# A change to a kernel

A Trainium2 kernel in raw Bass. Each change is traced through the code before it is run; then its result is given, and at the end why.

## The inputs

From the reference program:

~~~python
D_MODEL = 1024
BATCH = 1
SEQ = 512
DEPTH = 2
CHUNK = 64
Q_BLOCK = 128
N_A_LAYERS = DEPTH // 2
N_B_LAYERS = DEPTH - N_A_LAYERS
CONV_WIDTH = 31
D_FF = 4 * D_MODEL
N_HEADS = 8
QK_NOPE_DIM = 128
QK_ROPE_DIM = 64
QK_HEAD_DIM = QK_NOPE_DIM + QK_ROPE_DIM
V_HEAD_DIM = 128
Q_LORA_RANK = 384
KV_LORA_RANK = 256
ROPE_BASE = 10000.0
RMS_EPS = 1e-6
LN_EPS = 1e-5
DEPTH_2 = 1
DN_HEADS = 4
DN_HEAD_DIM = 128
DN_WIDTH = DN_HEADS * DN_HEAD_DIM
DN_QKV_WIDTH = 3 * DN_WIDTH
DN_CONV = 4
DN_CHUNK = 64
SWA_HEADS = 8
SWA_KV_HEADS = 2
SWA_HEAD_DIM = 64
SWA_GROUP = SWA_HEADS // SWA_KV_HEADS
SWA_WIDTH = SWA_HEADS * SWA_HEAD_DIM
SWA_KV_WIDTH = SWA_KV_HEADS * SWA_HEAD_DIM
WINDOW = 128
SWA_BLOCK = 128
REL_BUCKETS = 32
REL_MAX_DIST = 128
N_BRANCHES = 2
D_FF_2 = ((8 * D_MODEL // 3 + 255) // 256) * 256
D_IN = DN_QKV_WIDTH + DN_WIDTH + 2 * DN_HEADS + SWA_WIDTH + 2 * SWA_KV_WIDTH + N_BRANCHES * D_MODEL
EPS = 1e-6
_drawn_inputs = setup_inputs
def setup_inputs(seed=0):
    out = dict(first_inputs(seed))
    for name, value in second_inputs(seed + 1).items():
        if name != "x":
            out[name + "_2"] = value
    return out
def setup_inputs(seed=0):
    import zlib
    import numpy as np
    out = dict(_drawn_inputs(seed))
    spreads = {}
    factors = {'conv_b_pw1': 2.763,
     'conv_ln_b': 2.687,
     'mla_q_norm_g': 3.72,
     'attn_norm_2': 8.0,
     'dn_out_norm_2': 8.0,
     'swa_q_norm_2': 8.0,
     'swa_k_norm_2': 8.0,
     'swa_sinks_2': 200.0,
     'rel_bias_2': 23.291,
     'ffn_norm_2': 7.877}
    for name, (base, spread) in spreads.items():
        noise = np.random.default_rng([zlib.crc32(name.encode()), seed]).standard_normal(out[name].shape)
        drawn = base * np.exp(spread * noise) if base else spread * noise
        out[name] = __import__('jax').numpy.asarray(drawn.astype(out[name].dtype))
    for name, factor in factors.items():
        out[name] = (out[name] * factor).astype(out[name].dtype)
    return out
~~~

## The kernel

This version passes the check below. Parts that the changes do not touch are left out, as marked.

~~~python
import math
from contextlib import ExitStack
import concourse.bass as bass
from concourse import mybir
from concourse.alu_op_type import AluOpType as ALU
F32 = mybir.dt.float32
F32R = mybir.dt.float32r
ACT = mybir.ActivationFunctionType
AX_X = mybir.AxisListType.X
P = 128
SEQ = 512
TT = SEQ // P
# ... lines 13 to 72 left out
MIX0, FFN0, MIX1, FFN1, OUT = range(5)
# ... lines 74 to 100 left out
def build(nc, A, out):
    ctx = ExitStack()
    with ctx:
# ... lines 104 to 111 left out
        xh = sb("xh", [P, DT, SEQ], F32R)
# ... lines 113 to 124 left out
        ps = ctx.enter_context(nc.psum_tensor("ps", [P, 8, SEQ], F32))
# ... lines 126 to 204 left out
        pair_free = [sem("pair_free_even"), sem("pair_free_odd")]
# ... lines 206 to 208 left out
        dve_step, act_step = sem("dve_step"), sem("act_step")
# ... lines 210 to 229 left out
        rotated, roped = sem("rotated"), sem("roped")
# ... lines 231 to 273 left out
        def pre_norms(i):
            first = (("ffn_pre", 0, xh, xl), ("kv_in", 0, xh, xl), ("ffn_pre", DT, xh, xl), ("attn_norm", 0, hh, hl),
                     ("ffn_norm", 0, xh, xl))[i]
            sets = [(first, pre_hi, pre_lo, 2 * DT * i)]
            if i == FFN0:
# ... lines 279 to 407 left out
        def _(act):
# ... lines 409 to 445 left out
            def boundary(i):
# ... lines 447 to 493 left out
                if i == FFN0:
# ... lines 495 to 499 left out
                if i == FFN0:
# ... lines 501 to 524 left out
            split_heads("mix0_pre", lambda j: xh[:, j, :], 4)
            first_weights(1, 0)
            split_heads("mix0_pre", lambda j: xh[:, j, :], 2, 4)
            first_weights(1, 1).then_inc(hi_ready, 1)
            split_heads("mix0_pre", lambda j: xh[:, j, :], 2, 6)
# ... lines 530 to 631 left out
            pre_root_of(FFN0)
# ... lines 633 to 638 left out
            split_heads("kv", lambda j: xh[:, j, :], 2)
            head(c0 + 4)
            emptied(act, c0 + 2)
            for m in range(4):
# ... lines 643 to 645 left out
                if m == 2:
                    square("q", E[:, 5, :], 2)
                    root("q", Q_LORA, eps_rms)
                    split_heads("q", lambda j: xh[:, 2 + j, :], 3)
# ... lines 650 to 694 left out
            split_heads("attn2", lambda j: xh[:, j, :], 4)
            head(START["sv_ba"])
            split_heads("attn2", lambda j: xh[:, j, :], 4, 4)
# ... lines 698 to 866 left out
            for m in range(4):
# ... lines 868 to 872 left out
                act.activation(xh[:, 2 * m:2 * m + 2, :], ps[:, pair(c):pair(c) + 2, :], ACT.Copy).then_inc(merged_hi, 1)
# ... lines 874 to 925 left out
        def _(dve):
# ... lines 927 to 951 left out
            def boundary(i, full, evacuate):
# ... lines 953 to 1023 left out
                if i == FFN0:
# ... lines 1025 to 1039 left out
                if i == FFN0:
# ... lines 1041 to 1068 left out
            norm_split("mix0_pre", lambda j: resid[:, j, :], lambda j: vec("mix_pre", j),
                       lambda j: xh[:, j, :], lambda j: xl[:, j, :], between=between_splits)
# ... lines 1071 to 1250 left out
            dve.wait_ge(pre_root, FFN0 + 1)
# ... lines 1252 to 1254 left out
            norm_split("kv", lambda j: E[:, j, :], lambda j: vec("kv_norm", j), lambda j: xh[:, j, :],
                       lambda j: xl[:, j, :], 2)
            normed_pair(START["latent"] + 2, E[:, 4:6, :])
            norm_split("q", lambda j: E[:, 3 + j, :], lambda j: vec("q_norm", j), lambda j: xh[:, 2 + j, :],
# ... lines 1259 to 1319 left out
            norm_split("attn2", lambda j: resid[:, j, :], lambda j: vec("attn_norm", j),
                       lambda j: xh[:, j, :], lambda j: xl[:, j, :],
# ... lines 1322 to 1548 left out
            for m in range(4):
# ... lines 1550 to 1557 left out
                dve.tensor_tensor(xl[:, 2 * m:2 * m + 2, :], term, xh[:, 2 * m:2 * m + 2, :],
# ... lines 1559 to 1615 left out
                    multiplied(dve, c)
                    dve.tensor_tensor(gate, gate, root, ALU.mult)
                    dve.tensor_tensor(scaled_value, value, root, ALU.mult).then_inc(gate_scaled, 1)
                    dve.wait_ge(gate_ready, DT + k0 + j + 1)
                    dve.tensor_tensor(value, scaled_value, gate, ALU.mult).then_inc(hidden_raw, 1)
                    dve.wait_ge(hidden_hi, k0 + j + 1)
                    dve.tensor_tensor(in_form(c, hl[:, j, :]), value, in_form(c, hh[:, j, :]),
                                      ALU.subtract).then_inc(pair_free[c % 2], 1)
                for m in range(4):
                    add_output(c0 + n + m, m)
        @block.tensor
        def _(pe):
            def stats(stage, weights=ones, tiles=None):
                n, base = SQUARES[stage], SQUARES0[stage]
                tiles = tiles or range(n)
                if ROOTS_BEFORE[stage] and tiles[0] == 0:
                    pe.wait_ge(root_ready, ROOTS_BEFORE[stage])
                for j in tiles:
                    pe.wait_ge(squares_ready, base + j + 1)
                    pe.matmul(ps[:, STAT_BANKS[stage][0], :], weights, SQ[:, (base + j) % 2, :], start=j == 0,
                              stop=j == n - 1).then_inc(squares_summed, 1)
            def start_chunk(c, h=0):
                pe.wait_ge(lo_ready, h * 2 + (c + 1))
                if c >= 2:
                    pe.wait_ge(pair_free[c % 2], h + c // 2)
            def passes(hi, lo, whi_, wlo_):
                return ((whi_, hi), (whi_, lo), (wlo_, hi))
            def project(c, hi, lo, h=0, k_tiles=DT, k0=0, need=None, second=None, second_need=None,
                        paired=True, midway=None, hooks={}, start=True):
                if start:
                    start_chunk(c, h)
                p = c % 2
                order = ([(n, k) for k in range(k_tiles) for n in range(2)] if need and paired else
                         [(n, k) for n in range(2) for k in range(k_tiles)])
                for n, k in order:
                    if midway and (n, k) == (1, 0):
                        midway()
                    if (n, k) in hooks:
                        hooks[(n, k)]()
                    if n and second:
                        hi, lo = second
                    if need and n == 0:
                        need(k)
                    if second_need and n == 1:
                        second_need(k)
                    w = slice(k * 2 * P + n * P, k * 2 * P + (n + 1) * P)
                    for q, (wt, xt) in enumerate(passes(hi, lo, whi, wlo)):
                        ins = pe.matmul(ps[:, 2 * p + n, :], wt[:, p, w], xt[:, k0 + k, :],
                                        start=k == 0 and q == 0, stop=k == k_tiles - 1 and q == 2)
                ins.then_inc(chunk_done, 1)
            def project_half(c, half, hi, lo, need=None, second=None, second_need=None, midway=None):
                if half == 0:
                    start_chunk(c)
                p = c % 2
                order = ([(n, k) for k in range(DT) for n in range(2)] if need and not second else
                         [(n, k) for n in range(2) for k in range(DT)])
                for n, k in order:
                    if midway and (n, k) == midway[0]:
                        midway[1]()
                    if n and second:
                        hi, lo = second
                    if need and n == 0:
                        need(k)
                    if second_need and n == 1:
                        second_need(k)
                    w = slice(k * 2 * P + n * P, k * 2 * P + (n + 1) * P)
                    for q, (wt, xt) in enumerate(passes(hi, lo, whi, wlo)):
                        ins = pe.matmul(half_bank(c, half)[:, n, :], wt[:, p, w], xt[:, k, TOK[half]],
                                        start=(n, k, q) == (0, 0, 0), stop=(n, k, q) == (1, DT - 1, 2))
                if half:
                    ins.then_inc(chunk_done, 1)
                elif c in LAST or c + 1 in LAST:
                    ins.then_inc(half_done, 1)
            def post_sums(i, half, parts):
                for s in parts:
                    if s == 0:
                        pe.wait_ge(post_added, 3 * i + 3)
                    else:
                        pe.wait_ge(post_sq, 8 * i + 4 + 2 * half + (s + 1) // 2)
                    ins = pe.matmul(POST[half], ones, presum[:, TOK[half]] if s == 0 else sq_half[:, s - 1, :],
# ... lines 1696 to 1701 stand in the diff
                def need(s, half):
                    _, _, lo_sem, base = sets[s]
                    return lambda k: pe.wait_ge(lo_sem, base + DT * half + k + 1)
                project_half(last - 1, 0, hi, lo)
                project_half(last, 0, hi, lo, midway=((1, 0), lambda: post_sums(i, 0, (0,))))
                project_half(last - 1, 1, hi, lo, midway=((1, 0), lambda: post_sums(i, 0, (3, 4))))
                project_half(last, 1, hi, lo, midway=((1, 4), lambda: post_sums(i, 1, (0, 1, 2))))
# ... lines 1709 to 1714 stand in the diff
                    project_half(last + 1, half, hi, lo, need=need(0, half),
                                 midway=((0, 4), lambda: post_sums(i, 1, (3, 4))) if half == 0 else None)
                    project_half(last + 2, half, hi, lo, second=sets[1][0][2:] if two else None,
                                 second_need=need(1, half) if two else None,
                                 midway=((1, 4 if two else 0), pre_sums) if half else None)
            def operand(name):
                return lambda k: pe.wait_ge(split_done, SPLIT0[name] + k + 1)
            def project_tokens(c, k_tiles, n_out, need=None, hooks={}):
                start_chunk(c)
                p = c % 2
                per_bank = 2
                for t in range(TT):
                    dst = ps[:, 2 * p + t // per_bank, (t % per_bank) * n_out:(t % per_bank + 1) * n_out]
                    if t in hooks:
                        hooks[t]()
                    for k in range(k_tiles):
                        if need and t == 0:
                            need(k)
                        for q, (xt, wt) in enumerate(((xh, whi), (xh, wlo), (xl, whi))):
                            ins = pe.matmul(dst, xt[:, k, t * P:(t + 1) * P], wt[:, p, k * n_out:(k + 1) * n_out],
                                            start=k == 0 and q == 0, stop=k == k_tiles - 1 and q == 2)
                ins.then_inc(chunk_done, 1)
            pe.wait_ge(ones_loaded, 16)
            pe.wait_ge(squares_added, 1)
            pe.matmul(ps[:, SUMS, :], ones, Y[:, 0, :], start=True, stop=True).then_inc(squares_summed, DT)
            c0 = START["pw1"]
            ready = operand("mix0_pre")
            def first_need(k):
                if k == 0:
                    pe.wait_ge(first_lo, 1)
                if k == DT // 2:
                    pe.wait_ge(lo_ready, 1)
                ready(k)
            project(c0, xh, xl, need=first_need, start=False)
            def taps(j, h=0, more=0):
                at = j % 2
                pe.wait_ge(diag_ready, h * 2 + (j + 1))
                gated(pe, j, h)
                if 2 * h + j >= 2:
                    pe.wait_ge(conv_ready, 2 * h + j - 1)
                weights = [(k, diag[at][k]) for k in range(PE_TAPS)]
                weights += [(PE_TAPS + POOL_TAPS + i, last_diag[i]) for i in range(more)]
                for n, (k, w) in enumerate(weights):
                    ins = pe.matmul(ps[:, TAP_BANK[at], :], w, shifted(k, j, h), start=n == 0,
                                    stop=n == len(weights) - 1)
                ins.then_inc(pe_taps_done, 1)
            def shift_sums():
                for j in range(SHIFT_TILES):
                    pe.wait_ge(conv_ready, j + 1)
                    ins = pe.matmul(ps[:, SHIFT, :], ones, Y[:, j, :], start=j == 0, stop=j == SHIFT_TILES - 1)
                ins.then_inc(shift_summed, 1)
            for j in range(DT - 1):
                project(c0 + 1 + j, xh, xl, hooks={(0, 4): lambda: taps(j % 2, j // 2),
                                                   (1, 2): shift_sums if j == DT - 2 else lambda: None})
            taps(1, DT // 2 - 1, LAST_TAPS)
            pe.wait_ge(pair_free[1], DT // 2)
            def rest_sum(j):
                if j < DT - 1:
                    pe.wait_ge(tile_shifted, j + 1)
                else:
                    pe.wait_ge(last_shifted, 1)
                return pe.matmul(ps[:, REST_MEAN, :], ones, Y[:, j, :], start=j == 0, stop=j == DT - 1)
            def rest_square(j):
                at = SQUARES0["ln"] + j
                pe.wait_ge(squares_ready, at + 1)
                pe.matmul(ps[:, SUMS, :], ones, SQ[:, at % 2, :], start=j == 0, stop=j == DT - 1).then_inc(squares_summed, 1)
            for j in range(DT - 2):
                rest_sum(j)
            pe.wait_ge(conv_ready, DT - 1)
            for j in range(DT - 2):
                rest_square(j)
            rest_sum(DT - 2)
            rest_square(DT - 2)
            rest_sum(DT - 1).then_inc(rest_summed, 1)
            rest_square(DT - 1)
            c0 = START["pw2"]
            project(c0, hh, hl, need=operand("ln"))
            def distance_bias():
                pe.wait_ge(rows_loaded, 64)
                pe.wait_ge(rel_ones, 1)
                pe.wait_ge(onehot_loaded, 16)
                pe.matmul(ps[0:SW_H, 6, 0:RELW], small[0:BUCKETS + 1, COLS["rel"][0]:COLS["rel"][1]], onehot, start=True,
                          stop=True).then_inc(rel_summed, 1)
            project(c0 + 1, hh, hl, hooks={(0, 2): distance_bias})
            boundary(MIX0, hh, hl)
            def ffn(layer):
                c0 = START[f"ffn_{layer}"]
                def block_of(b, first=0, n=8):
                    for j in range(first, 4):
                        project(c0 + j, xh, xl, b * 4)
                    for j in range(4, n):
                        project(c0 + j, hh, hl, b * 4, need=(lambda k: pe.wait_ge(
                            hidden_ready, b * 4 + (16 * layer + k // 2 + 1)) if k % 2 == 0 else None)
                            if j == 4 else None)
                block_of(0, 2)
                with pe.Fori(1, FF_BLOCKS - 1) as b:
                    block_of(b)
                block_of(FF_BLOCKS - 1, 0, 6)
                boundary(2 * layer + 1, hh, hl)
            ffn(0)
            c = START["latent"]
            stats("kv")
            project(c + 2, hh, hl)
            emptied(pe, c + 1)
            pe.wait_ge(tables_loaded, 16)
            pe.matmul(ps[:, 6, :], rotate, E[:, 2, :], start=True, stop=True).then_inc(rotated, 1)
            for m in range(4):
# ... lines 1822 to 1827 stand in the diff
                if r == 0:
# ... lines 1829 to 1834 stand in the diff
                          start=True, stop=True).then_inc(rotated, 1)
            for m in range(4):
                project_tokens(START["uv"] + m, 2, 256)
            for m in range(2):
                emptied(pe, START["wo"] - 1 - m)
            pe.wait_ge(roped, 5)
            pe.wait_ge(root_ready, STAGE_NO["q"] + 1)
            pe.wait_ge(root_read, READS0["q"] + 3)
            def attend(n_keys, group, name, score, values):
                def scores(it):
                    if it >= 4:
                        pe.wait_ge(probs_scaled, it - 3)
                    score(it, ps[:, SCORE[it % 4], :]).then_inc(scores_ready, 1)
                def turn(it):
                    pe.wait_ge(probs_scaled, it + 1)
                    if it >= 2:
                        pe.wait_ge(probs_back, it - 1)
                    for j in range(n_keys(it) // P):
                        ins = pe.transpose(ps[:, TURN[it % 2], j * P:(j + 1) * P], NT[:, it % 2, j * P:(j + 1) * P],
                                           ident)
                    ins.then_inc(probs_turned, 1)
                def times_values(it):
                    blocks = n_keys(it) // P
                    pe.wait_ge(probs_back, it + 1)
                    g = it // group
                    if it % group == 0 and g >= 2:
                        pe.wait_ge(split_done, SPLIT0[name] + g - 1)
                    dst, lhs = values(it, ps[:, OUTPUT[g % 2], :])
                    for j in range(blocks):
                        ins = pe.matmul(dst, lhs(j), SQ[:, it % 2, j * P:(j + 1) * P], start=j == 0,
                                        stop=j == blocks - 1)
                    ins.then_inc(pv_done, 1)
                for it in range(3):
                    scores(it)
                for it in range(32):
                    if it + 3 < 32:
                        scores(it + 3)
                    turn(it)
                    if it > 0:
                        times_values(it - 1)
                times_values(31)
            def mla_score(n, bank):
                h, i = n // 4, n % 4
                q, nk = slice(i * P, (i + 1) * P), (i + 1) * P
                pe.matmul(bank[:, 0:nk], Y[:, h, q], Z[:, h, 0:nk], start=True, stop=False)
                return pe.matmul(bank[:, 0:nk], E[:, h // 2, q], E[:, 4 + h % 2, 0:nk], start=False, stop=True)
            attend(lambda n: (n % 4 + 1) * P, 4, "heads", mla_score,
                   lambda n, bank: (bank[:, (n % 4) * P:(n % 4 + 1) * P],
                                    lambda j: V[:, j, (n // 4) * P:(n // 4 + 1) * P]))
            project(START["wo"], hh, hl, need=operand("heads"), paired=False)
            project(START["wo"] + 1, hh, hl)
            boundary(MIX1, hh, hl)
            ffn(1)
            def unit_scores(u):
                j, i = u // 4, u % 4
                if u >= 2:
                    pe.wait_ge(probs_scaled, UNIT0 + u - 1)
                keys = slice(max(i - 1, 0) * P, (i + 1) * P)
                for h in range(2):
                    ins = pe.matmul(ps[:, UNIT_SCORE[u % 2], h * 2 * P:h * 2 * P + unit_keys(u)],
                                    Y[:, j, i * P:(i + 1) * P], Y[:, 4 + 2 * (j // 2) + h, keys], start=True, stop=True)
                ins.then_inc(scores_ready, 1)
            def unit_turn(u):
                pe.wait_ge(probs_scaled, UNIT0 + u + 1)
                if u:
                    pe.wait_ge(probs_back, UNIT0 + u)
                for h in range(2):
                    for b in range(unit_keys(u) // P):
                        at = slice((2 * h + b) * P, (2 * h + b + 1) * P)
                        ins = pe.transpose(ps[:, UNIT_TURN, at], NT[:, u % 2, at], ident)
                ins.then_inc(probs_turned, 1)
            def unit_values(u):
                j, i, blocks = u // 4, u % 4, unit_keys(u) // P
                pe.wait_ge(probs_back, UNIT0 + u + 1)
                if i == 0 and j:
                    pe.wait_ge(split_done, SPLIT0["swa"] + j)
                for h in range(2):
                    for b in range(blocks):
                        v0 = (max(i - 1, 0) + b) * P + j // 2 * SW_D
                        ins = pe.matmul(ps[h * SW_D:(h + 1) * SW_D, UNIT_OUT, i * P:(i + 1) * P],
# ... lines 1915 to 1940 left out
            def slot(s, hooks):
# ... lines 1942 to 1956 left out
                for m in range(3 * DT):
# ... lines 1958 to 1961 left out
                    wt, xt = passes(xh, xl, whi, wlo)[m % 3]
# ... lines 1963 to 2001 left out
            def side(n):
                for i in range(side_at[0], side_at[0] + n):
                    j, r = i // 36, i % 36
                    c, p = START["side"] + j, (START["side"] + j) % 2
                    if r < 24:
# ... lines 2007 to 2011 left out
                        hi, lo = xh, xl
# ... lines 2013 to 2137 left out
            project(c, xh, xl, hooks={(0, 4): lambda: chunk_out(2 * TT - 2), (1, 0): lambda: with_state(2 * TT - 1),
                                      (1, 4): lambda: chunk_out(2 * TT - 1)})
            project(c + 1, xh, xl, hooks={(0, 7): lambda: turn_out(0), (1, 1): lambda: turn_out(1),
                                          (1, 3): lambda: turn_out(2), (1, 5): lambda: turn_out(3)})
            project(c + 2, xh, xl)
            project(c + 3, xh, xl)
# ... lines 2144 to 2146 left out
            project(c, xh, xl, need=lambda k: emptied(pe, START["dn"] + k // 2))
            project(c + 1, xh, xl)
            project_half(c + 2, 0, xh, xl)
            project_half(c + 3, 0, xh, xl)
            project_half(c + 2, 1, xh, xl)
            project_half(c + 3, 1, xh, xl)
# ... lines 2153 to 2156 left out
            for half in range(2):
                project_half(c + 4, half, xh, xl, need=lambda k: pe.wait_ge(lo_sem, base + DT * half + k + 1))
                project_half(c + 5, half, xh, xl, midway=((1, 0), pre_sums) if half else None)
            for c0, n, k0 in gated_blocks():
                for j in range(0 if k0 else 2, n):
                    project(c0 + j, xh, xl)
# ... lines 2163 to 2287 left out
~~~

## The check

Each version is built for the chip and then run in the instruction-level simulator with its race detector on. The run must end, and the outputs must be finite and agree with the reference within bounds. A version can fail by a data race, a semaphore race, a deadlock, NaN or inf, wrong values, a read of memory that it has not written, or a refusal by the build. The simulator fills memory that was never written with NaN and refuses most reads of bytes that still belong to an earlier tile.

## Change 1, to the kernel above

~~~diff
--- before.py
+++ after.py
@@ -1696,6 +1696,9 @@
                                     start=s == 0, stop=s == 4)
                 if s == 4:
                     ins.then_inc(post_summed, 1)
+            def keep_busy(n):
+                for m in range(n):
+                    pe.matmul(ps[:, 7, :], xh[:, m % 2, 0:P], xh[:, m % 2, :], start=True, stop=True)
             def boundary(i, hi, lo):
                 last = LAST[i]
                 sets = pre_norms(i)
@@ -1709,6 +1712,8 @@
                 hi, lo = sets[0][0][2:]
                 two = i == FFN0
                 def pre_sums():
+                    if i == FFN0:
+                        keep_busy(20)
                     pe.wait_ge(pre_added, 2 * i + 2)
                     pe.matmul(ps[:, PRE_SUMS, :], ones, Z[:, 0, :], start=True, stop=True).then_inc(pre_summed, 1)
                 for half in range(2):
@@ -1822,6 +1827,7 @@
                 project(START["uk"] + m, xh, xl, k_tiles=2, need=operand("kv") if m == 0 else None)
                 if m == 1:
                     stats("q")
+            keep_busy(11)
             for m in range(6):
                 project(START["uq"] + m, xh, xl, k_tiles=3, k0=2, need=operand("q") if m == 0 else None)
             for r in range(4):
@@ -1829,6 +1835,8 @@
                     emptied(pe, START["uq"] + 4)
                 if r == 2:
                     emptied(pe, START["uq"] + 5)
+                if r == 2:
+                    keep_busy(8)
                 if r >= 1:
                     pe.wait_ge(roped, r)
                 pe.matmul(ps[:, 6 + (r + 1) % 2, :], rotate, SQ[:, r, :] if r < 2 else rope_raw[:, r - 2, :],
~~~

### Trace

1. Hunks, in order.
 - `keep_busy(n)` is new: n matmuls into all of `ps[:, 7, :]`, stationary `xh[:, m % 2, 0:P]`, moving `xh[:, m % 2, :]`, with no wait and no increment.
 - `pre_sums` calls `keep_busy(20)` when `i == FFN0`, before `pre_added`.
 - `keep_busy(11)` is added after the `uk` loop.
 - `keep_busy(8)` is added at `r == 2` in the rotation loop, after `emptied(pe, START["uq"] + 5)` and before `pe.wait_ge(roped, r)`.

2. Is the new matmul legal? `xh` is `[P, DT, SEQ]` F32R, so the operands are 128x128 and 128x512. The output is 512 fp32 values, 2 KiB, exactly one bank of `ps [P, 8, SEQ]`. The Trainium skill's PSUM page allows one bank per matmul, and both operands sit in SBUF. `start=True, stop=True` overwrites. That closes legality.

3. Are the `xh` reads in `pre_sums` ordered? The call sits midway in `project_half(last + 2, 1, ...)`. Before it, `project_half(last + 1, half, hi, lo, need=need(0, half))` waited on `lo_sem` up to `base + DT*half + k + 1` for both halves, and `sets[0]` for FFN0 is `("kv_in", 0, xh, xl)`. Tiles 0 and 1 are therefore written over all 512 tokens, assuming the low part follows the high part as the split does. The next writer is ACT's `split_heads("kv", lambda j: xh[:, j, :], 2)`, after `pre_root_of(FFN0)`. The root needs `pre_summed`, which comes after the 20 matmuls on PE, and matmuls complete in program order. The reads close on that chain.

4. Is bank 7 free there? The half chunks use `half_bank(c, half)`; `POST`, `PRE_SUMS` and `STAT_BANKS` are assigned in lines left out. No printed line puts a live value in bank 7 at that point, so this stays unresolved.

5. `keep_busy(11)`: who holds `xh[:, 0:2]`? The first `uk` project waits `operand("kv")` for k = 0 and 1, so both tiles are written. `split_heads("q", lambda j: xh[:, 2 + j, :], 3)` writes tiles 2 to 4, disjoint. The next writer of tiles 0 and 1 is "attn2", much later. The SBUF side closes.

6. Bank 7 at that call: the key rotation went to `ps[:, 6, :]`, so it is not touched. `stats("q")` writes `STAT_BANKS["q"][0]`, whose number is left out. Were it 7, the sums could be lost; the printed lines do not settle it.

7. Rotation loop by hand. Before it, the key rotation uses bank 6 and `rotated` becomes 1.
 - r=0: waits `emptied(uq + 4)`, writes bank 6 + 1 % 2 = 7, `rotated` 2.
 - r=1: waits `roped` 1 (key result consumed), writes bank 6 + 2 % 2 = 6, `rotated` 3.
 - r=2: waits `emptied(uq + 5)`, runs the eight matmuls into bank 7, and only then waits `roped` 2 and writes bank 7 + 0, again 7.
 - r=3: waits `roped` 3 and writes bank 6.
 The later `pe.wait_ge(roped, 5)` matches one key plus four query rotations, so `roped` 2 is the release of the r=0 result.

8. Is the r=0 result consumed before the eight matmuls? At r=2 PE has seen only `roped` 1. Bank 7 holds the r=0 rotation, which the roping engine still has to read. In the old order `roped` 2 stood between that read and the next write to bank 7; now eight writes go ahead of it.

9. Could `emptied(pe, START["uq"] + 5)` supply the order? It states that chunk uq + 5 has left its own pair of banks, those feeding `rope_raw`. It would cover bank 7 only if the emptying engine had first done the r=0 roping or waited for it. Those lines are left out, but the separate `roped` wait protects this bank, and copying out uq + 5 needs no rotation result. The printed lines give no edge from the bank 7 read to the eight writes.

10. What follows? PE writes bank 7 while another engine reads it or has yet to read it. The PSUM page says the chip does not arbitrate a TensorE write against a reader on one bank and quadrant; it raises a collision. Values could be wrong too, but the unordered access comes first.

11. Deadlock: `keep_busy` neither waits nor increments, and every count is unchanged, so no cycle appears.

12. Weighing: the SBUF reads hold; banks in steps 4 and 6 are open; step 7's write ahead of `roped` 2 is the firm fault. The forecast is a data race on PSUM bank 7 at r = 2.

Verdict before the run: it fails with a data race (chance of passing: 17 in 100).

### Result

The version failed with a data race.

~~~text
PsumBankConflict: PSUM bank conflict (core 0): PE WRITE(ps) and the earlier DVE READ(ps) both use PSUM bank 7, partitions 0-31, and nothing orders them: the earlier instruction is DVE instruction #434 and engine PE is only synchronized with DVE instructions through #433.
Prior Instruction I-4687 : DVE TensorTensor wait:S[rotated]>=2 out=[dt.float32@NT_set:[[1024, 128], [1, 512]]] in=[dt.float32@ps_set+3584:[[4096, 128], [1, 512]], dt.float32@Z_set+7680:[[8192, 128], [1, 512]]] op=AluOpType.mult  update:S[dve_step]++1
Current Instruction I-9337 :  PE Matmult wait:S[pair_free_even]>=29 out=[dt.float32@ps_set+3584:[[4096, 128], [1, 512]]] in=[dt.float32r@xh_set:[[4096, 128], [1, 512]], dt.float32r@xh_set:[[4096, 128], [1, 128]]] start_tensor_calc=True stop_tensor_calc=True tile_size=(128, 128) tile_position=(0, 0) 
~~~

## Trying a fix

Steps 7 and 8 found it. `I-9337` is the first matmul of `keep_busy(8)`, writing bank 7 (3584 / 512); DVE #434 reads the r=0 rotation there after `rotated` 2. PE knows DVE only through #433, so the eight matmuls must follow `roped` 2.

~~~diff
--- before.py
+++ after.py
@@ -1836,8 +1836,8 @@
                 if r == 2:
                     emptied(pe, START["uq"] + 5)
+                if r >= 1:
+                    pe.wait_ge(roped, r)
                 if r == 2:
                     keep_busy(8)
-                if r >= 1:
-                    pe.wait_ge(roped, r)
                 pe.matmul(ps[:, 6 + (r + 1) % 2, :], rotate, SQ[:, r, :] if r < 2 else rope_raw[:, r - 2, :],
                           start=True, stop=True).then_inc(rotated, 1)
~~~

At r=2 the eight writes now follow the same `roped` 2 wait that already guards the rotation into bank 7, and that rotation overwrites them in PE order. No count changes and no wait is added. The calls with 20 and 11 matmuls stand; a fault from a left-out use of bank 7, or wrong values, could still show, but the run reached the rotations without one. Chance of passing: 90 in 100.

The patched version passed the check.

The run confirms that the eight matmuls may write bank 7 once `roped` 2 has arrived; the patched version was not run on a chip. The patch cures the race and keeps all three `keep_busy` calls. It gives up having the eight fillers run while PE waits for `roped` 2. That `I-9337` is "the first matmul" is only likely, since `emptied` is left out. The calls with 20 and 11 passed along with it, neither tested alone.

## Why change 1 failed

The rule comes from the message and the Trainium skill's PSUM page: two engines on one bank and quadrant need an ordering. Before the change, `pe.wait_ge(roped, r)` at r = 2 stood ahead of the next write to bank 7 and released it. The page says the chip does not arbitrate and that colliding reads return wrong data. If the matmuls ran wholly before the read, the rotation would already be overwritten. A chip could therefore return wrong values; the changed version was not run on one.

The trace in hindsight. The forecast was right, and steps 7 and 8 decided it. One sentence of step 5 is false: the next writer of `xh` tiles 0 and 1 is not "attn2". `pre_norms` gives MIX1 the set `("ffn_pre", DT, xh, xl)`, and `boundary(MIX1, hh, hl)` and `ffn(1)`, which reads `xh`, come before it. That boundary still follows the eleven matmuls on PE, so the step's conclusion stands.

Step 9 argued from left-out lines that the emptied wait gives no edge; the result settles that. Step 3's link from the root to `pre_summed` rests on left-out lines too. The bank 7 doubts of steps 4 and 6 are settled for the simulator alone: the patched version keeps `keep_busy(20)` and `keep_busy(11)`.

To carry over. When filler matmuls are added on TensorE, find the last access by each other engine, read or write, to their PSUM bank in the quadrants they write. Check that a wait which orders the fillers after each such access stands before the first filler, not just before the next real matmul.
